# A change to a kernel

A Trainium2 kernel in raw Bass. Each change is traced through the code before it is run; then its result is given, and at the end why.

## The inputs

From the reference program:

~~~python
D_MODEL = 1024
BATCH = 1
SEQ = 256
DEPTH = 1
DEC_BATCH = 8
DEC_SEQ = 8
PAST_LEN = 2048
PAGE_SIZE = 128
N_BRANCH = 4
BRANCH_W = D_MODEL // 4
POOL_WINDOWS = (2, 4, 8, 16)
POOL_GROUPS = len(POOL_WINDOWS)
POOL_GW = BRANCH_W // POOL_GROUPS
POOL_HIST = max(POOL_WINDOWS) - 1
CONF_WIDTH = 31
CONF_HIST = CONF_WIDTH - 1
SCONV_WIDTH = 3
SCONV_HIST = SCONV_WIDTH - 1
CHUNK = 128
SGU_HEADS = 4
SGU_HW = BRANCH_W // SGU_HEADS
N_GROUPS = 4
EXPERTS_PER_GROUP = 8
N_EXPERTS = N_GROUPS * EXPERTS_PER_GROUP
TOP_K = 2
D_EXPERT = D_MODEL // 4
RMS_EPS = 1e-6
LN_EPS = 1e-5
COLS = (BRANCH_W, 2 * BRANCH_W, 3 * BRANCH_W, 2 * BRANCH_W, N_BRANCH * D_MODEL)
IN_COLS = sum(COLS)
SPLITS = [sum(COLS[:i + 1]) for i in range(len(COLS) - 1)]
kernel_name = 'hybrid_pool_conv_sgu_hmoe_step'
~~~

The reference program's inputs, by name, type and shape:

~~~text
x_prompt: float32 [1, 256, 1024]
x_sample: float32 [8, 8, 1024]
state_pool: float32 [1, 8, 15, 256]
state_conv: float32 [1, 8, 30, 256]
state_sconv: float32 [1, 8, 2, 256]
norm1_g: float32 [1, 1024]
w_in: float32 [1, 1024, 6144]
pool_w: float32 [1, 4, 64, 64]
pool_scale: float32 [1, 256]
conf_dw: float32 [1, 31, 256]
conf_dw_b: float32 [1, 256]
conf_ln_g: float32 [1, 256]
conf_ln_b: float32 [1, 256]
sconv_w: float32 [1, 3, 256]
sgu_ln_g: float32 [1, 256]
sgu_ln_b: float32 [1, 256]
sgu_ws: float32 [1, 4, 128, 128]
sgu_b: float32 [1, 4, 128]
w_branch: float32 [1, 4, 256, 1024]
w_out: float32 [1, 1024, 1024]
norm2_g: float32 [1, 1024]
router_g: float32 [1, 1024, 4]
router_g_b: float32 [1, 4]
router_e: float32 [1, 1024, 32]
router_e_b: float32 [1, 32]
w_gate: float32 [1, 32, 1024, 256]
w_up: float32 [1, 32, 1024, 256]
w_down: float32 [1, 32, 256, 1024]
final_g: float32 [1024]
~~~

## The kernel

This version passes the check below. Parts that the changes do not touch are left out, as marked.

~~~python
from contextlib import ExitStack
import concourse.bass as bass
from concourse import mybir
F32 = mybir.dt.float32
F32R = mybir.dt.float32r
I32 = mybir.dt.int32
ALU = mybir.AluOpType
ACT = mybir.ActivationFunctionType
AX_X = mybir.AxisListType.X
P = 128
D = 1024
KT = D // P
NPR, NB, NS = 256, 8, 8
NSM = NB * NS
T = NPR + NSM
TILES = ((0, 128), (128, 128), (256, 64))
NT = len(TILES)
BW = 256
# ... lines 19 to 23 left out
NG, EG = 4, 8
NE = NG * EG
PAIRS = NE // 2
QE = 4
QUADS = NE // QE
F = 256
FK = F // P
CAP = 64
QS = QE * CAP
CH = 256
N_PROJ = 2048 // CH
N_GATE = NBR * D // CH
N_OUT = D // CH
# ... lines 37 to 39 left out
TAIL = 96
# ... lines 41 to 47 left out
def build(nc, a, o):
# ... lines 49 to 52 left out
    def sem(name):
        if name not in sems:
            sems[name] = ctx.enter_context(nc.semaphore(name))
        return sems[name]
# ... lines 57 to 65 left out
    x_tok = sb("x_tok", [P, NT, D])
    ident = sb("ident", [P, P])
    before = sb("before", [P, P])
    ones = sb("ones", [P, P])
# ... lines 70 to 76 left out
    ss = sb("ss", [P, NT])
    ssc = sb("ssc", [P, NT, N_OUT])
    ms = sb("ms", [P, NT])
    root = sb("root", [P, NT])
# ... lines 81 to 84 left out
    banks = [ctx.enter_context(nc.psum_tensor(f"bank{i}", [P, 512], F32)) for i in range(8)]
    mixer = ExitStack()
    def pa(name, shape, dt=F32):
        return sb(name, shape, dt, mixer)
# ... lines 89 to 99 left out
    pext = pa("pext", [P, CT, EP])
    prm = pa("prm", [P, CT, NPRM])
    wsT = pa("wsT", [P, 4, P])
    wsS = pa("wsS", [NSM, 4, NSM])
    bS = pa("bS", [P, CT, P])
    pw = pa("pw", [P, CT, P])
    cext = pa("cext", [P, CT, EC])
    zext = pa("zext", [P, CT, ES])
    cacc = pa("cacc", [P, CT, T])
# ... lines 109 to 118 stand in the diff
    wh = [pa(f"wh{q}", [P, KT + CT, CH], F32R) for q in range(2)]
    wl = [pa(f"wl{q}", [P, KT + CT, CH], F32R) for q in range(2)]
    proj_flat = proj[:, :, :].rearrange("p k t -> p (k t)")
    xs = proj_flat[:, 0:NT * D].rearrange("p (t d) -> p t d", t=NT)
    junk = proj_flat[:, 4 * D:5 * D]
# ... lines 124 to 130 left out
    def pb(name, shape, dt=F32):
        return sb(name, shape, dt, moe)
    with nc.sbuf_tensor("xn2", [P, NT, D], F32) as xn2:
        pass
    yh = pb("yh", [P, 2, D], F32R)
# ... lines 136 to 142 stand in the diff
    gsh = pb("gsh", [P, NT, NG])
    geq = pb("geq", [P, NT, NG])
# ... lines 145 to 148 left out
    lem = pb("lem", [P, NT, NE])
    eqm = pb("eqm", [P, NT, NE])
    oh = [pb(f"oh{w}", [P, NT, NE]) for w in range(2)]
    topv = [pb(f"topv{w}", [P, NT]) for w in range(2)]
    tidx = pb("tidx", [P, NT])
    tw = [pb(f"tw{w}", [P, NT]) for w in range(2)]
    both = pb("both", [P, NT, NE])
# ... lines 156 to 161 stand in the diff
    ovs = pb("ovs", [P, 1])
# ... lines 163 to 168 stand in the diff
    slot_w = pb("slot_w", [P, 2])
    sg = [pb(f"sg{s}", [P, F]) for s in range(2)]
# ... lines 171 to 177 stand in the diff
    w_in3 = a["w_in"][0].rearrange("(k p) n -> p k n", p=P)
    w_out3 = a["w_out"][0].rearrange("(k p) n -> p k n", p=P)
# ... lines 180 to 189 left out
    def smp(ap):
        return ap[:, :, NPR:T].rearrange("p c (b s) -> p c b s", b=NB)
# ... lines 192 to 196 left out
    FIRST_OUT = N_PROJ + N_GATE
    ring = banks[0:3]
    psG = banks[3:5]
    psT = banks[5]
    psY = banks[6:8]
    BACK = [(t, half) for t in range(NT) for half in range(2)]
    IN_BANK = (0, 1, 2, 0)
    BACK_BANK = (1, 2, 0, 1, 2, 0)
    TURN_BANK = (1, 2)
    NORM_BANK = (banks[0], banks[1], banks[2], banks[6], banks[0], banks[1])
    block = ctx.enter_context(nc.Block())
    @block.sync
    def _(sp):
        for t, (_, n) in enumerate(TILES):
            sp.dma_start(x_tok[0:n, t, :], x_rows[t]).then_inc(x_in[t], 16)
            if t == 0:
                sp.dma_start(g1b[:, :], a["norm1_g"][0:1, :].to_broadcast([P, D])).then_inc(sem("g1_in"), 16)
# ... lines 214 to 240 left out
        for c in range(2, N_PROJ):
            sp.wait_ge(sem("lo_done"), 2 * (c - 1))
            load_plain(c)
            if c == 3:
                s2 = sem("small2_in")
                sp.dma_start(g2b[:, :], a["norm2_g"][0:1, :].to_broadcast([P, D])).then_inc(s2, 16)
                sp.dma_start(gfb[:, :], a["final_g"].rearrange("(u d) -> u d", u=1).to_broadcast([P, D])).then_inc(s2, 16)
# ... lines 248 to 250 left out
                sp.dma_start(rb[:, NG:NG + NE], a["router_e_b"][0:1, :].to_broadcast([P, NE])).then_inc(s2, 16)
                sp.dma_start(o["pool_s"][0, :, 0:HP - NS, :],
                             a["state_pool"][0, :, NS:HP, :]).then_inc(sem("out_dma"), 16)
                sp.dma_start(o["conv_s"][0, :, 0:HC - NS, :],
                             a["state_conv"][0, :, NS:HC, :]).then_inc(sem("out_dma"), 16)
        def load_branch(i, branch):
            for m in range(4):
                q = m % 2
                sp.wait_ge(sem("lo_done"), i * 8 + 2 * (N_PROJ + m - 1))
                sp.dma_start(raw[q][:, 0:KT, :],
                             w_in3[:, :, bass.ds(branch * D + (N_PROJ + m) * CH, CH)]).then_inc(raw_in[q], 16)
                sp.dma_start(raw[q][:, KT:KT + CT, :],
                             w_br3[:, bass.ds(branch * CT, CT), m * CH:(m + 1) * CH]).then_inc(wbr_in[q], 16)
        load_branch(0, ORDER[0])
        with sp.Fori(1, NBR - 1) as i:
            load_branch(i, i + 1)
        load_branch(NBR - 1, ORDER[3])
# ... lines 268 to 274 stand in the diff
                             v_tok[0:NSM, 2, :]).then_inc(sem("out_dma"), 16)
                sp.wait_ge(sem("tail_done"), 2)
                sp.dma_start(o["pool_p"][0, 0], tail_sb[32 - HP:32, 0, :]).then_inc(sem("out_dma"), 16)
                sp.dma_start(o["conv_p"][0, 0], tail_sb[32 - HC:32, 1, :]).then_inc(sem("out_dma"), 16)
# ... lines 279 to 288 stand in the diff
                sp.dma_start(wgu[s][j][:, 0, :, :], w_gate4[e]).then_inc(sem(f"wgu_in{s}"), 16)
                sp.dma_start(wgu[s][j][:, 1, :, :], w_up4[e]).then_inc(sem(f"wgu_in{s}"), 16)
# ... lines 291 to 297 stand in the diff
        sp.dma_start(o["pool_s"][0, :, HP - NS:HP, :],
                     tail_dram[0].rearrange("(b s) c -> b s c", b=NB)).then_inc(sem("out_dma"), 16)
        sp.dma_start(o["conv_s"][0, :, HC - NS:HC, :],
                     tail_dram[1].rearrange("(b s) c -> b s c", b=NB)).then_inc(sem("out_dma"), 16)
        sp.dma_start(o["sconv_s"][0],
                     tail_dram[2].rearrange("(b s) c -> b s c", b=NB)[:, NS - HS:NS, :]).then_inc(sem("out_dma"), 16)
        def load_quad(i):
            sp.wait_ge(sem("gu_mm"), i * 2 + 1)
            load_pair(i * 2 + 2, 0)
            if not isinstance(i, int):
                sp.wait_ge(sem("dn_mm"), i * 2)
                load_down(i * 2 + 1, 1)
            sp.wait_ge(sem("gu_mm"), i * 2 + 2)
            load_pair(i * 2 + 3, 1)
            sp.wait_ge(sem("dn_mm"), i * 2 + 1)
            load_down(i * 2 + 2, 0)
        load_quad(0)
        with sp.Fori(1, QUADS - 1) as i:
            load_quad(i)
        sp.wait_ge(sem("dn_mm"), PAIRS - 2)
        load_down(PAIRS - 1, 1)
        sp.wait_ge(sem("flag_ready"), 1)
        flag = sp.value_load(flag_i[0:1, 0:1], min_val=0, max_val=2 * T)
        with sp.If(flag > 0):
            with sp.Fori(0, NE) as e:
                sp.wait_ge(sem("ov_free"), e + 1)
                sp.dma_start(wgu[0][0][:, 0, :, :], w_gate4[e]).then_inc(sem("ov_in"), 16)
                sp.dma_start(wgu[0][0][:, 1, :, :], w_up4[e]).then_inc(sem("ov_in"), 16)
                sp.dma_start(wd[0][0][:, :, :], w_down4[e]).then_inc(sem("ov_in"), 16)
            sp.wait_ge(sem("ov_free"), NE + 1)
        for t, (_, n) in enumerate(TILES):
            sp.wait_ge(sem("y_done"), t + 1)
            sp.dma_start(y_rows[t], x_tok[0:n, t, :]).then_inc(sem("out_dma"), 16)
        sp.wait_ge(sem("out_dma"), 16 * (7 + 3 + NT))
    @block.gpsimd
    def _(pool):
# ... lines 334 to 354 left out
        def lo(c, q, kn):
            for h, rows in enumerate((slice(0, KH), slice(KH, kn))):
                pool.wait_ge(sem("hi_done"), c * 2 + (h + 1))
                g.tensor_tensor(wl[q][:, rows, :], raw[q][:, rows, :], wh[q][:, rows, :].bitcast(F32),
                                ALU.subtract).then_inc(sem("lo_done"), 1)
# ... lines 360 to 371 left out
        g.tensor_copy(rw[:, :, NG:NG + NE], re[:, :, :]).then_inc(sem("rw_done"), 1)
# ... lines 373 to 375 left out
        with pool.Fori(0, N_OUT // 2) as i:
            for q in range(2):
                lo(i * 2 + (FIRST_OUT + q), q, KT)
        pool.wait_ge(sem("wo_mm"), 1)
        g.iota(iog[:, :, :], pattern=[[0, NT], [1, NG]], base=-NG, channel_multiplier=0,
               allow_small_or_imprecise_dtypes=True)
        g.iota(ioe[:, :, :], pattern=[[0, NT], [1, NE]], base=-NE, channel_multiplier=0,
               allow_small_or_imprecise_dtypes=True)
# ... lines 384 to 393 stand in the diff
        pe.wait_ge(sem("const_done"), 3)
        for u in range(2 * NT):
            t, h = u // 2, u % 2
            n = TILES[t][1]
# ... lines 398 to 421 left out
        def split_product(out, wq, k0, kn, cols, mh, ml, m0, half=None):
            for k in range(kn):
                if k == KH and half is not None:
                    pe.wait_ge(sem("lo_done"), half)
# ... lines 426 to 478 left out
        def v_mix():
            pe.wait_ge(sem("v_tok_done"), 2)
            pe.wait_ge(sem("wsS_in"), 16 * NB)
# ... lines 482 to 528 left out
        def out_tile(c, t):
            q = c % 2
            t0, n = TILES[t]
# ... lines 532 to 534 left out
            for k in range(KT):
                if c == 0 and t == 0 and k % 2 == 0:
                    pe.wait_ge(sem("mg_lo"), k // 2 + 1)
                if t == 0 and k % KH == 0:
                    pe.wait_ge(sem("lo_done"), 2 * (FIRST_OUT + c) + k // KH + 1)
# ... lines 540 to 543 left out
            last.then_inc(sem("wo_mm"), 1)
# ... lines 545 to 551 left out
        def logits(t):
            t0, n = TILES[t]
# ... lines 554 to 566 left out
        pe.wait_ge(sem("wo_add"), NT * (N_OUT - 1))
# ... lines 568 to 577 left out
        for t in range(NT):
            for u in range(t + 1):
                last = mm(banks[6][:, t * NE:(t + 1) * NE], (before if u == t else ones)[:, :], both[:, u, :],
                          start=(u == 0), stop=(u == t))
        last.then_inc(sem("cum_mm"), 1)
        pe.wait_ge(sem("ovs_done"), 1)
        mm(banks[6][:, 256:257], ones[:, :], ovs[:, :], start=True, stop=True).then_inc(sem("ovs_mm"), 1)
        def rows_in(i):
            pe.wait_ge(sem("g_built"), i + 1)
            for u in range(4):
                if not (isinstance(i, int) and i == 0):
                    if u == 0:
                        pe.wait_ge(sem("xg_done"), i * 4)
                    elif u == 3:
                        pe.wait_ge(sem("xg_done"), i * 4 + 1)
                elif u == 3:
                    pe.wait_ge(sem("xg_done"), 1)
# ... lines 595 to 611 stand in the diff
            pe.wait_ge(sem("xg_done"), i * 4 + 4)
            pe.wait_ge(sem(f"wgu_in{s}"), i * 64 + 64)
            if not (isinstance(p, int) and p < 2):
                pe.wait_ge(sem("h_done"), p - 1)
            for k in range(KT):
                for j in range(2):
                    q = 64 * j
                    last = mm(psG[s][q:q + 64, :].rearrange("p (w f) -> p w f", w=2),
                              xgT[:, k, (2 * s + j) * CAP:(2 * s + j + 1) * CAP],
                              wgu[s][j][:, :, k, :], start=(k == 0), stop=(k == KT - 1), tile_position=(0, q))
            last.then_inc(sem("gu_mm"), 1)
        def turn_hidden(p, s, i):
            pe.wait_ge(sem("h_done"), p + 1)
            pe.wait_ge(sem("cw_ev"), i + 1)
            if not (isinstance(p, int) and p == 0):
                pe.wait_ge(sem("hte_done"), p)
            for k in range(FK):
                last = tr(psT[:, k * P:(k + 1) * P], hh[s][:, k:F:FK], ident[:, :])
            last.then_inc(sem("ht_mm"), 1)
        def down(p, s, i):
            pe.wait_ge(sem("hte_done"), p + 1)
            pe.wait_ge(sem(f"wd_in{s}"), i * 32 + 32)
            if not (isinstance(p, int) and p == 0):
                pe.wait_ge(sem("yl_done"), p * 2)
            for half in range(2):
                for k in range(FK):
                    for j in range(2):
                        q = 64 * j
                        last = mm(psY[half][q:q + 64, :], hhT[s][:, k, q:q + 64],
                                  wd[s][j][:, k, half * 512:(half + 1) * 512],
                                  start=(k == 0), stop=(k == FK - 1), tile_position=(0, q))
            last.then_inc(sem("dn_mm"), 1)
        def back(i, after):
            pe.wait_ge(sem("yl_done"), i * 4 + 4)
            pe.wait_ge(sem("st_ev"), i * 2 + 2)
            for u, (t, half) in enumerate(BACK):
                t0, n = TILES[t]
                if u >= 3:
                    pe.wait_ge(sem("sc_add"), i * 6 + (u - 2))
                elif after == "rows":
                    pe.wait_ge(sem("xg_done"), i * 4 + (10 + u))
                out = ring[BACK_BANK[u]][0:n, :]
                for m in range(2):
                    for y, first in ((yh, True), (yl, False)):
                        last = mm(out, slot_tok[:, m, t0:t0 + n], y[:, m, half * 512:(half + 1) * 512],
                                  start=(m == 0 and first), stop=(m == 1 and not first))
                last.then_inc(sem("sc_mm"), 1)
        def turn_slots(i):
            pe.wait_ge(sem("gs_built"), i + 1)
            for m in range(2):
                if isinstance(i, int) and i == 0:
                    pe.wait_ge(sem("xg_done"), 4 + 2 + m)
                else:
                    pe.wait_ge(sem("sc_add"), i * 6)
                for t, (t0, n) in enumerate(TILES):
                    last = tr(ring[TURN_BANK[m]][:, t0:t0 + n],
                              onehot_s[0:n, t, 2 * m:2 * m + 2, :].rearrange("p e c -> p (e c)").bitcast(F32),
                              ident[0:n, 0:n])
                last.then_inc(sem("st_mm"), 1)
        def quad(i):
            first, end = isinstance(i, int) and i == 0, isinstance(i, int) and i == QUADS - 1
            if not first:
                turn_hidden(i * 2 - 1, 1, i)
# ... lines 675 to 691 stand in the diff
        quad(0)
        with pe.Fori(1, QUADS - 1) as i:
# ... lines 694 to 700 stand in the diff
            with pe.Fori(0, NE) as e:
                pe.wait_ge(sem("ov_in"), e * 48 + 48)
                for t, (t0, n) in enumerate(TILES):
                    pe.wait_ge(sem("ov_acc"), e * NT + (t + 1))
                    for k in range(KT):
                        last = mm(psG[0][0:n, :].rearrange("p (w f) -> p w f", w=2), xn2T[:, k, t0:t0 + n],
                                  wgu[0][0][:, :, k, :], start=(k == 0), stop=(k == KT - 1))
                    last.then_inc(sem("ov_gu"), 1)
                    pe.wait_ge(sem("ov_h"), e * NT + (t + 1))
                    for k in range(FK):
                        last = tr(psT[:, k * P:(k + 1) * P], hh[0][:, k:F:FK], ident[:, :])
                    last.then_inc(sem("ov_ht"), 1)
                    pe.wait_ge(sem("ov_hte"), e * NT + (t + 1))
                    for half in range(2):
                        for k in range(FK):
                            last = mm(psY[half][0:n, :], hhT[0][:, k, 0:n],
# ... lines 717 to 723 stand in the diff
        def load_table(n, func):
            f(unread[:, n:n + 1], epsb[:, :], func)
        act.wait_ge(sem("const_done"), 1)
        load_table(0, ACT.Sqrt)
        for t, (_, n) in enumerate(TILES):
# ... lines 729 to 731 left out
            f(junk[0:n, :], x_tok[0:n, t, :], ACT.Square, accum_out=ss[0:n, t:t + 1]).then_inc(sem("x_sq"), 1)
            act.wait_ge(sem("x_ms"), t + 1)
            f(root[:, t:t + 1], ms[:, t:t + 1], ACT.Sqrt).then_inc(sem("x_root"), 1)
        def hi(c, q, kn):
            act.wait_ge(raw_in[q], (c - q) // 2 * 16 + 16 if isinstance(c, int) else c * 8 + (16 - 8 * q))
# ... lines 737 to 739 left out
            for rows in (slice(0, KH), slice(KH, kn)):
                f(wh[q][:, rows, :], raw[q][:, rows, :], ACT.Copy).then_inc(sem("hi_done"), 1)
        def rows_high(t):
            t0, n = TILES[t]
# ... lines 744 to 756 left out
        for c in range(N_PROJ):
# ... lines 758 to 761 left out
            if c == 1:
                act.wait_ge(sem("prep_done"), 3)
                act.wait_ge(sem("const_done"), 6)
                for b in range(NB):
                    act.dma_start(wsS[b * NS:(b + 1) * NS, :, b * NS:(b + 1) * NS],
                                  wsT[0:NS, :, 0:NS]).then_inc(sem("wsS_in"), 16)
# ... lines 768 to 781 left out
        def norm_rows_out(t):
            t0, n = TILES[t]
# ... lines 784 to 786 left out
        def square(n):
            act.wait_ge(sem("ln_cent"), n)
            f(sqb[:, :, :], (vn if n == 1 else cacc)[:, :, :], ACT.Square).then_inc(sem("ln_sq"), 1)
        def sqrt(n):
# ... lines 791 to 793 left out
            f(lnr[:, :], banks[7][:, 0:T], ACT.Sqrt, bias=epsb[:, 0:1]).then_inc(sem("ln_root"), 1)
# ... lines 795 to 841 left out
        def part_square(c, t):
# ... lines 843 to 846 left out
            f(sq_out[0:n, :], x_tok[0:n, t, c * CH:(c + 1) * CH], ACT.Square,
              accum_out=ssc[0:n, t, c:c + 1]).then_inc(sem("n2_sq"), 1)
        for c in range(N_OUT - 1):
            for t in range(NT):
                part_square(c, t)
            if c < 2:
                hi(FIRST_OUT + 2 + c, c, KT)
        for t in range(NT):
            part_square(N_OUT - 1, t)
            act.wait_ge(sem("n2_ms"), t + 1)
            f(root[:, t:t + 1], ms[:, t:t + 1], ACT.Sqrt).then_inc(sem("n2_root"), 1)
# ... lines 858 to 864 stand in the diff
        act.wait_ge(sem("tdiff_done"), 1)
        f(ex[:, :], tidx[:, :], ACT.Exp).then_inc(sem("rt_exp"), 1)
        def rows_out(i):
            for u in range(4):
                act.wait_ge(sem("ga_mm"), i * 4 + (u + 1))
                f(xgT[:, 2 * u:2 * u + 2, :], ring[IN_BANK[u]][:, :].rearrange("p (k c) -> p k c", k=2),
                  ACT.Copy).then_inc(sem("xg_done"), 1)
        def silu(p, s):
            act.wait_ge(sem("gu_mm"), p + 1)
            if not (isinstance(p, int) and p < 2):
                act.wait_ge(sem("h_done"), p - 1)
            f(sg[s][:, :], psG[s][:, 0:F], ACT.Silu).then_inc(sem("sg_done"), 1)
        def y_high(p, s):
            act.wait_ge(sem("dn_mm"), p + 1)
            for half in range(2):
                f(yh[:, s, half * 512:(half + 1) * 512], psY[half][:, :], ACT.Copy).then_inc(sem("yh_done"), 1)
        def slots_out(i):
            for m in range(2):
                act.wait_ge(sem("st_mm"), i * 2 + (m + 1))
                f(slot_tok[:, m, :], ring[TURN_BANK[m]][:, 0:T], ACT.Copy).then_inc(sem("st_ev"), 1)
        def quad(i):
            first, end = isinstance(i, int) and i == 0, isinstance(i, int) and i == QUADS - 1
# ... lines 887 to 904 stand in the diff
            with act.Fori(0, NE) as e:
# ... lines 906 to 911 stand in the diff
                load_table(3, ACT.Sqrt)
            act.wait_ge(sem("sc_add"), 6 * (QUADS - 1) + 2 * t + 2)
            if t:
                act.wait_ge(sem("f_sq"), t)
            f(junk2[0:n, :], x_tok[0:n, t, :], ACT.Square, accum_out=ss[0:n, t:t + 1]).then_inc(sem("f_sq"), 1)
        for t in range(NT):
            act.wait_ge(sem("f_ms"), t + 1)
            f(root[:, t:t + 1], ms[:, t:t + 1], ACT.Sqrt).then_inc(sem("f_root"), 1)
    @block.vector
    def _(dve):
        v = nc.vector
        own = Steps(dve, "dve_step")
        def scale(t, sums, name):
            v.tensor_scalar(ms[:, t:t + 1], sums, 1.0 / D, RMS_EPS, ALU.mult, ALU.add).then_inc(sem(name + "_ms"), 1)
            dve.wait_ge(sem(name + "_root"), t + 1)
            own.step(v.reciprocal(rstd[:, t:t + 1], root[:, t:t + 1]))
            own.last()
        for t, (_, n) in enumerate(TILES):
# ... lines 930 to 935 left out
        for u in range(2 * NT):
            t, h = u // 2, u % 2
            t0, n = TILES[t]
            dve.wait_ge(sem("xT_hi"), u + 1)
            v.tensor_tensor(xl[:, 4 * h:4 * h + 4, t0:t0 + n],
                            banks[u][:, :].rearrange("p (k c) -> p k c", c=P)[:, :, 0:n],
                            xh[:, 4 * h:4 * h + 4, t0:t0 + n].bitcast(F32), ALU.subtract).then_inc(sem("xT_lo"), 1)
# ... lines 943 to 983 left out
        v.tensor_tensor(vn[:, :, :], vn[:, :, :], proj[:, 0:2, :], ALU.subtract).then_inc(sem("pool_ready"), 1)
# ... lines 985 to 999 left out
        for ct, part in conv_parts:
            v.tensor_scalar(acc_view(cacc, ct, part), tap_view(cext, LC, HC, ct, part, 0),
                            prm[:, ct, PRM["dw"]:PRM["dw"] + 1], prm[:, ct, PRM["dwb"]:PRM["dwb"] + 1],
                            ALU.mult, ALU.add).then_inc(conv, 1)
        def tap(k):
            for n, (ct, part) in enumerate(conv_parts):
                dve.wait_ge(conv, k * 4 + (n - 3))
                acc = acc_view(cacc, ct, part)
                v.scalar_tensor_tensor(acc, tap_view(cext, LC, HC, ct, part, k), prm[:, ct, bass.ds(k, 1)], acc,
                                       ALU.mult, ALU.add).then_inc(conv, 1)
        def br_low(n, val):
            dve.wait_ge(sem("br_hi"), n + 1)
            v.tensor_tensor(brl[:, n * CT:(n + 1) * CT, :], val, brh[:, n * CT:(n + 1) * CT, :].bitcast(F32),
                            ALU.subtract).then_inc(sem("br_ready"), 1)
# ... lines 1014 to 1020 left out
        def merge(i, j):
# ... lines 1022 to 1030 left out
            v.tensor_tensor(merged[:, j, :], merged[:, j, :], prod[j % 2][:, :], ALU.add).then_inc(sem("mg_add"), 1)
        def center(src, dst):
            mean = banks[6][:, 0:T].unsqueeze(1).to_broadcast([P, CT, T])
            v.tensor_tensor(dst, src, mean, ALU.subtract).then_inc(sem("ln_cent"), 1)
# ... lines 1035 to 1075 left out
        v.tensor_copy(v_tok[:, 0:2, :], banks[6][:, :].rearrange("p (t c) -> p t c", t=2)).then_inc(sem("v_tok_done"), 1)
        v.tensor_copy(v_tok[0:NSM, 2, :], banks[7][0:NSM, 0:BW]).then_inc(sem("v_tok_done"), 1)
# ... lines 1078 to 1082 left out
        for ct in range(CT):
# ... lines 1084 to 1086 left out
            v.tensor_tensor(proj[:, 14 + ct, NPR:T].rearrange("p (b s) -> p b s", b=NB),
                            banks[6 + ct][:, NPR:T].rearrange("p (b s) -> p b s", b=NB),
                            bS[:, ct, 0:NS].unsqueeze(1).to_broadcast([P, NB, NS]), ALU.add).then_inc(sem("mix_read"), 1)
# ... lines 1090 to 1109 left out
        v.tensor_copy(tail_sb[:, 0:2, :], banks[6][0:TAIL, :].rearrange("p (x c) -> p x c", x=2)).then_inc(sem("tail_done"), 1)
        v.tensor_copy(tail_sb[:, 2, :], banks[7][0:TAIL, 0:BW]).then_inc(sem("tail_done"), 1)
# ... lines 1112 to 1116 left out
        def merged_low(n):
            dve.wait_ge(sem("mg_hi"), n + 1)
            v.tensor_tensor(brl[:, 2 * n:2 * n + 2, :], merged[:, 2 * n:2 * n + 2, :],
                            brh[:, 2 * n:2 * n + 2, :].bitcast(F32), ALU.subtract).then_inc(sem("mg_lo"), 1)
# ... lines 1121 to 1126 left out
        def norm_rows_out(t):
            t0, n = TILES[t]
# ... lines 1129 to 1131 left out
        for c in range(N_OUT):
            for t, (_, n) in enumerate(TILES):
                dve.wait_ge(sem("wo_mm"), NT * c + t + 1)
                xc = x_tok[0:n, t, c * CH:(c + 1) * CH]
                v.tensor_tensor(xc, xc, banks[3 * (c % 2) + t][0:n, 0:CH], ALU.add).then_inc(sem("wo_add"), 1)
                if c == N_OUT - 1:
                    dve.wait_ge(sem("n2_sq"), NT * c + t + 1)
                    own.step(v.tensor_reduce(ss[0:n, t:t + 1], ssc[0:n, t, :], axis=AX_X, op=ALU.add))
                    own.last()
                    scale(t, ss[:, t:t + 1], "n2")
                    if t == 0:
                        dve.wait_ge(sem("small2_in"), 16 * N_SMALL2)
                    v.scalar_tensor_tensor(xn2[0:n, t, :], x_tok[0:n, t, :], rstd[0:n, t:t + 1], g2b[0:n, :],
                                           ALU.mult, ALU.mult).then_inc(sem("n2_done"), 1)
# ... lines 1146 to 1151 stand in the diff
        def wide(x, n):
            return x.unsqueeze(2).to_broadcast([P, NT, n])
        dve.wait_ge(sem("lg_mm"), NT)
        dve.wait_ge(sem("moe_const"), 1)
        logits = banks[7][:, 0:NT * 64].rearrange("p (t c) -> p t c", t=NT)[:, :, 0:NG + NE]
        v.tensor_tensor(lgt[:, 0:2, :], logits[:, 0:2, :], rb[:, :].unsqueeze(1).to_broadcast([P, 2, NG + NE]), ALU.add)
        op(v.tensor_tensor(lgt[0:NSM, 2, :], logits[0:NSM, 2, :], rb[0:NSM, :], ALU.add))
        op(v.tensor_reduce(gmax[:, :], lgt[:, :, 0:NG], axis=AX_X, op=ALU.max))
        v.tensor_tensor(gsh[:, :, :], lgt[:, :, 0:NG], wide(gmax[:, :], NG), ALU.subtract).then_inc(sem("gsh_done"), 1)
# ... lines 1161 to 1180 left out
        v.tensor_tensor(both[:, :, :], oh[0][:, :, :], oh[1][:, :, :], ALU.add).then_inc(sem("both_done"), 1)
        v.tensor_tensor(tidx[:, :], topv[1][:, :], topv[0][:, :], ALU.subtract).then_inc(sem("tdiff_done"), 1)
        dve.wait_ge(sem("rt_exp"), 2)
        op(v.tensor_reduce(psel[:, :], gex[:, :, :], axis=AX_X, op=ALU.add))
        v.reciprocal(psel[:, :], psel[:, :])
        op(v.tensor_scalar(tw[0][:, :], ex[:, :], 1.0, None, ALU.add))
        op(v.reciprocal(tw[0][:, :], tw[0][:, :]))
        op(v.tensor_tensor(tw[0][:, :], tw[0][:, :], psel[:, :], ALU.mult))
        op(v.tensor_tensor(tw[1][:, :], tw[0][:, :], ex[:, :], ALU.mult))
# ... lines 1190 to 1199 stand in the diff
            v.tensor_tensor(out[:, :, :, :], pos[:, :, bass.ds(i * QE, QE)].unsqueeze(3).to_broadcast([P, NT, QE, CAP]),
# ... lines 1201 to 1207 stand in the diff
        dve.wait_ge(sem("ovs_mm"), 1)
# ... lines 1209 to 1217 stand in the diff
                dve.wait_ge(sem("ht_mm"), p - 1)
            v.scalar_tensor_tensor(hh[s][:, :], sg[s][:, :], slot_w[:, s:s + 1],
                                   psG[s][:, F:2 * F], ALU.mult, ALU.mult).then_inc(sem("h_done"), 1)
        def hidden_T(p, s):
            dve.wait_ge(sem("ht_mm"), p + 1)
            v.tensor_copy(hhT[s][:, :, :], psT[:, 0:FK * P].rearrange("p (k c) -> p k c", k=FK)).then_inc(sem("hte_done"), 1)
        def y_low(p, s):
            for half in range(2):
                dve.wait_ge(sem("yh_done"), p * 2 + (half + 1))
                cols = slice(half * 512, (half + 1) * 512)
                v.tensor_tensor(yl[:, s, cols], psY[half][:, :], yh[:, s, cols].bitcast(F32),
                                ALU.subtract).then_inc(sem("yl_done"), 1)
        def add_back(i, u):
            t, half = BACK[u]
# ... lines 1232 to 1238 stand in the diff
                hidden_T(i * 2 - 1, 1)
                dve.wait_ge(sem("st_mm"), i * 2)
            one_hot(onehot_s, i, "gs_built")
            if not end:
                dve.wait_ge(sem("cw_mm"), i + 1)
                one_hot(onehot, i + 1, "g_built")
            dve.wait_ge(sem("cw_ev"), i + 1)
# ... lines 1246 to 1252 stand in the diff
                weights_out(i + 1)
# ... lines 1254 to 1259 stand in the diff
        with dve.Fori(1, QUADS - 1) as i:
# ... lines 1261 to 1270 stand in the diff
                dve.wait_ge(sem("ov_acc"), e * NT + 1)
                v.tensor_copy(ov_cw[:, :], cwo[:, :, e]).then_inc(sem("ov_cw"), 1)
                dve.wait_ge(sem("ov_cw"), e + 1)
                for t, (_, n) in enumerate(TILES):
                    dve.wait_ge(sem("ov_sg"), e * NT + (t + 1))
                    v.scalar_tensor_tensor(hh[0][0:n, :], sg[0][0:n, :], ov_cw[0:n, t:t + 1],
                                           psG[0][0:n, F:2 * F], ALU.mult, ALU.mult).then_inc(sem("ov_h"), 1)
                    dve.wait_ge(sem("ov_ht"), e * NT + (t + 1))
                    v.tensor_copy(hhT[0][:, :, 0:n],
                                  psT[:, 0:FK * P].rearrange("p (k c) -> p k c", k=FK)[:, :, 0:n]).then_inc(sem("ov_hte"), 1)
                    dve.wait_ge(sem("ov_dn"), e * NT + (t + 1))
# ... lines 1282 to 1287 stand in the diff
            dve.wait_ge(sem("f_sq"), t + 1)
            scale(t, ss[:, t:t + 1], "f")
            v.scalar_tensor_tensor(x_tok[0:n, t, :], x_tok[0:n, t, :], rstd[0:n, t:t + 1], gfb[0:n, :],
                                   ALU.mult, ALU.mult).then_inc(sem("y_done"), 1)
    ctx.close()
_INS = ['x_prompt', 'x_sample', 'state_pool', 'state_conv', 'state_sconv', 'norm1_g', 'w_in', 'pool_w', 'pool_scale',
# ... lines 1294 to 1316 left out
~~~

## The check

Each version is built for the chip and then run in the instruction-level simulator with its race detector on. The run must end, and the outputs must be finite and agree with the reference within bounds. A version can fail by a data race, a semaphore race, a deadlock, NaN or inf, wrong values, a read of memory that it has not written, or a refusal by the build. The simulator fills memory that was never written with NaN and refuses most reads of bytes that still belong to an earlier tile.

## Change 1, to the kernel above

~~~diff
--- before.py
+++ after.py
@@ -109,10 +109,10 @@
     vn = pa("vn", [P, CT, T])
     sqb = pa("sqb", [P, CT, T])
     lnr = pa("lnr", [P, T])
+    v_tok = pa("v_tok", [P, NT, BW])
+    tail_sb = pa("tail_sb", [TAIL, 3, BW])
     sig = [pa(f"sig{q}", [P, T]) for q in range(2)]
     prod = [pa(f"prod{q}", [P, T]) for q in range(2)]
-    v_tok = pa("v_tok", [P, NT, BW])
-    tail_sb = pa("tail_sb", [TAIL, 3, BW])
     brh = pa("brh", [P, NBR * CT, T], F32R)
     brl = pa("brl", [P, NBR * CT, T], F32R)
     raw = [pa(f"raw{q}", [P, KT + CT, CH]) for q in range(2)]
@@ -136,7 +136,7 @@
     yl = pb("yl", [P, 2, D], F32R)
     xn2T = pb("xn2T", [P, KT, T])
     xnh = pb("xnh", [P, NT, D], F32R)
-    xnl = pb("xnl", [P, NT, D], F32R)
+    xnl = pb("xnl", [P, 2, D], F32R)
     lgt = pb("lgt", [P, NT, NG + NE])
     iog = pb("iog", [P, NT, NG])
     ioe = pb("ioe", [P, NT, NE])
@@ -156,6 +156,7 @@
     pos = pb("pos", [P, NT, NE])
     over = pb("over", [P, NT, NE])
     cwt = pb("cwt", [P, NT, NE])
+    cwr = pb("cwr", [P, NT, 2, NE], F32R)
     cwo = pb("cwo", [P, NT, NE])
     rtmp = pb("rtmp", [P, NT, NE])
     slot_no = pb("slot_no", [P, CAP])
@@ -163,6 +164,7 @@
     flag_i = pb("flag_i", [P, 1], I32)
     ov_cw = pb("ov_cw", [P, NT])
     ex = pb("ex", [P, NT])
+    wgu = [[pb(f"wgu0{j}", [P, 2, KT, F]) for j in range(2)]]
     onehot = pb("onehot", [P, NT, QE, CAP], F32R)
     onehot_s = pb("onehot_s", [P, NT, QE, CAP], F32R)
     slot_tok = pb("slot_tok", [P, 2, T], F32R)
@@ -171,7 +173,7 @@
     hh = [pb(f"hh{s}", [P, F]) for s in range(2)]
     hhT = [pb(f"hhT{s}", [P, FK, P]) for s in range(2)]
     xgT = pb("xgT", [P, KT, QS])
-    wgu = [[pb(f"wgu{s}{j}", [P, 2, KT, F]) for j in range(2)] for s in range(2)]
+    wgu.append([pb(f"wgu1{j}", [P, 2, KT, F]) for j in range(2)])
     wd = [[pb(f"wd{s}{j}", [P, FK, D]) for j in range(2)] for s in range(2)]
     junk2 = xgT[:, :, :].rearrange("p k t -> p (k t)")[:, 0:D]
     moe.close()
@@ -268,7 +270,7 @@
         for c in range(FIRST_OUT, FIRST_OUT + N_OUT):
             sp.wait_ge(sem("lo_done"), 2 * (c - 1))
             load_plain(c)
-            if c == FIRST_OUT + 1:
+            if c == FIRST_OUT:
                 sp.wait_ge(sem("v_tok_done"), 2)
                 sp.dma_start(o["sguv_p"][0, 0], v_tok[:, 1, :]).then_inc(sem("out_dma"), 16)
                 sp.dma_start(o["sguv_s"][0].rearrange("b s c -> (b s) c"),
@@ -279,10 +281,6 @@
                 sp.dma_start(o["sconv_p"][0, 0], tail_sb[32 - HS:32, 2, :]).then_inc(sem("out_dma"), 16)
                 sp.dma_start(tail_dram.rearrange("x r c -> r x c"),
                              tail_sb[32:TAIL, :, :]).then_inc(sem("tail_out"), 16)
-        sp.wait_ge(sem("wo_mm"), NT * N_OUT)
-        sp.wait_ge(sem("out_dma"), 16 * 7)
-        sp.wait_ge(sem("tail_out"), 16)
-        sp.wait_ge(sem("wsS_in"), 16 * NB)
         def load_pair(p, s):
             for j in range(2):
                 e = p * 2 + j
@@ -291,7 +289,12 @@
         def load_down(p, s):
             for j in range(2):
                 sp.dma_start(wd[s][j][:, :, :], w_down4[p * 2 + j]).then_inc(sem(f"wd_in{s}"), 16)
+        sp.wait_ge(sem("mg_lo"), 4)
+        sp.wait_ge(sem("out_dma"), 16 * 7)
+        sp.wait_ge(sem("tail_out"), 16)
+        sp.wait_ge(sem("wsS_in"), 16 * NB)
         load_pair(0, 0)
+        sp.wait_ge(sem("wo_mm"), NT * N_OUT)
         load_pair(1, 1)
         load_down(0, 0)
         load_down(1, 1)
@@ -384,10 +387,9 @@
         g.iota(slot_no[:, :], pattern=[[1, CAP]], base=0, channel_multiplier=0,
                allow_small_or_imprecise_dtypes=True)
         g.memset(lgt[:, :, :], 0.0).then_inc(sem("moe_const"), 1)
-        for t, (_, n) in enumerate(TILES):
-            pool.wait_ge(sem("xn_hi"), t + 1)
-            g.tensor_tensor(xnl[0:n, t, :], xn2[0:n, t, :], xnh[0:n, t, :].bitcast(F32),
-                            ALU.subtract).then_inc(sem("xn_lo"), 1)
+        for t in range(2):
+            pool.wait_ge(sem("xn_hi"), t + 2)
+            g.tensor_tensor(xnl[:, t, :], xn2[:, t, :], xnh[:, t, :].bitcast(F32), ALU.subtract).then_inc(sem("xn_lo"), 1)
     @block.tensor
     def _(pe):
         mm, tr = nc.tensor.matmul, nc.tensor.transpose
@@ -595,17 +597,17 @@
                 for j in range(2):
                     k = 2 * u + j
                     out = ring[IN_BANK[u]][:, j * QS:(j + 1) * QS]
-                    for t, (_, n) in enumerate(TILES):
-                        slots = onehot[0:n, t, :, :].rearrange("p e c -> p (e c)")
-                        mm(out, xnh[0:n, t, k:D:KT], slots, start=(t == 0), stop=False)
-                        last = mm(out, xnl[0:n, t, k:D:KT], slots, start=False, stop=(t == NT - 1))
+                    for t, rows in ((0, xnh), (0, xnl), (1, xnh), (1, xnl), (2, xnh)):
+                        last = mm(out, rows[:, t, k:D:KT], onehot[:, t, :, :].rearrange("p e c -> p (e c)"),
+                                  start=(t == 0 and rows is xnh), stop=(t == 2))
                 last.then_inc(sem("ga_mm"), 1)
         def weights_in(i):
-            pe.wait_ge(sem("cwt_done"), 1)
+            pe.wait_ge(sem("cwr_done"), 2)
             for m in range(2):
                 for t, (_, n) in enumerate(TILES):
-                    slots = onehot[0:n, t, 2 * m:2 * m + 2, :].rearrange("p e c -> p (e c)").bitcast(F32)
-                    last = mm(psT[:, 256 + 2 * m:258 + 2 * m], slots, cwt[0:n, t, bass.ds(i * QE + 2 * m, 2)],
+                    slots = onehot[0:n, t, 2 * m:2 * m + 2, :].rearrange("p e c -> p (e c)")
+                    last = mm(psT[:, 256 + 4 * m:260 + 4 * m].rearrange("p (w e) -> p w e", w=2), slots,
+                              cwr[0:n, t, :, bass.ds(i * QE + 2 * m, 2)],
                               start=(t == 0), stop=(t == NT - 1))
             last.then_inc(sem("cw_mm"), 1)
         def gate_up(p, s, i):
@@ -675,17 +677,24 @@
             gate_up(i * 2, 0, i)
             if not first:
                 down(i * 2 - 1, 1, i - 1)
-            gate_up(i * 2 + 1, 1, i)
-            turn_hidden(i * 2, 0, i)
             if not end:
+                gate_up(i * 2 + 1, 1, i)
+                turn_hidden(i * 2, 0, i)
                 rows_in(i + 1)
                 pe.wait_ge(sem("hte_done"), i * 2 + 1)
                 weights_in(i + 1)
+            else:
+                turn_hidden(i * 2, 0, i)
             if not first:
                 back(i - 1, None if end else "rows")
+            if end:
+                turn_slots(i)
+                gate_up(i * 2 + 1, 1, i)
             down(i * 2, 0, i)
-            turn_slots(i)
-        pe.wait_ge(sem("xn_lo"), NT)
+            if not end:
+                turn_slots(i)
+        pe.wait_ge(sem("xn_lo"), 2)
+        pe.wait_ge(sem("xn_lo_s"), 1)
         rows_in(0)
         weights_in(0)
         pe.wait_ge(sem("flag_ready"), 1)
@@ -694,7 +703,6 @@
             quad(i)
         quad(QUADS - 1)
         turn_hidden(PAIRS - 1, 1, QUADS - 1)
-        down(PAIRS - 1, 1, QUADS - 1)
         flag = pe.value_load(flag_i[0:1, 0:1], min_val=0, max_val=2 * T)
         with pe.If(flag > 0):
             pe.wait_ge(sem("ov_free"), 1)
@@ -717,7 +725,24 @@
                                       wd[0][0][:, k, half * 512:(half + 1) * 512],
                                       start=(k == 0), stop=(k == FK - 1))
                     last.then_inc(sem("ov_dn"), 1)
-        back(QUADS - 1, None)
+        def back_part(u, m):
+            t, half = BACK[u]
+            t0, n = TILES[t]
+            for y, first in ((yh, True), (yl, False)):
+                last = mm(banks[u][0:n, :], slot_tok[:, m, t0:t0 + n], y[:, m, half * 512:(half + 1) * 512],
+                          start=(m == 0 and first), stop=(m == 1 and not first))
+            return last
+        pe.wait_ge(sem("yl_done"), PAIRS * 2 - 2)
+        pe.wait_ge(sem("st_ev"), QUADS * 2)
+        pe.wait_ge(sem("sc_add"), 6 * (QUADS - 1))
+        for u in range(5):
+            back_part(u, 0)
+        down(PAIRS - 1, 1, QUADS - 1)
+        pe.wait_ge(sem("yl_done"), PAIRS * 2)
+        for u in range(6):
+            if u == 5:
+                back_part(u, 0)
+            back_part(u, 1).then_inc(sem("sc_mm"), 1)
     @block.scalar
     def _(act):
         f = nc.scalar.activation
@@ -858,7 +883,8 @@
             if t:
                 norm_rows_out(t - 1)
         norm_rows_out(2)
-        for t, (_, n) in enumerate(TILES):
+        for t in (2, 0, 1):
+            n = TILES[t][1]
             f(xnh[0:n, t, :], xn2[0:n, t, :], ACT.Copy).then_inc(sem("xn_hi"), 1)
         act.wait_ge(sem("gsh_done"), 1)
         f(gex[:, :, :], gsh[:, :, :], ACT.Exp).then_inc(sem("rt_exp"), 1)
@@ -887,18 +913,21 @@
             silu(i * 2, 0)
             if not first:
                 y_high(i * 2 - 1, 1)
+            if end:
+                slots_out(i)
             silu(i * 2 + 1, 1)
             if not end:
                 rows_out(i + 1)
             y_high(i * 2, 0)
-            slots_out(i)
+            if not end:
+                slots_out(i)
         rows_out(0)
-        act.wait_ge(sem("xn_lo"), NT)
+        act.wait_ge(sem("xn_lo"), 2)
+        act.wait_ge(sem("xn_lo_s"), 1)
         quad(0)
         with act.Fori(1, QUADS - 1) as i:
             quad(i)
         quad(QUADS - 1)
-        y_high(PAIRS - 1, 1)
         act.wait_ge(sem("flag_ready"), 1)
         flag = act.value_load(flag_i[0:1, 0:1], min_val=0, max_val=2 * T)
         with act.If(flag > 0):
@@ -906,6 +935,7 @@
                 for t, (_, n) in enumerate(TILES):
                     act.wait_ge(sem("ov_gu"), e * NT + (t + 1))
                     f(sg[0][0:n, :], psG[0][0:n, 0:F], ACT.Silu).then_inc(sem("ov_sg"), 1)
+        y_high(PAIRS - 1, 1)
         for t, (_, n) in enumerate(TILES):
             if t == 0:
                 act.wait_ge(sem("sg_done"), PAIRS)
@@ -1146,6 +1176,8 @@
                     if t:
                         norm_rows_out(t - 1)
         norm_rows_out(2)
+        dve.wait_ge(sem("xn_hi"), 1)
+        v.tensor_tensor(xnh[64:128, 2, :], xn2[0:64, 2, :], xnh[0:64, 2, :].bitcast(F32), ALU.subtract).then_inc(sem("xn_lo_s"), 1)
         def op(ins):
             own.step(ins)
             own.last()
@@ -1190,10 +1222,16 @@
         op(v.tensor_tensor(cwt[:, :, :], oh[0][:, :, :], wide(tw[0][:, :], NE), ALU.mult))
         op(v.tensor_tensor(rtmp[:, :, :], oh[1][:, :, :], wide(tw[1][:, :], NE), ALU.mult))
         v.tensor_tensor(cwt[:, :, :], cwt[:, :, :], rtmp[:, :, :], ALU.add).then_inc(sem("cwt_done"), 1)
+        def weight_halves():
+            dve.wait_ge(sem("cwt_done"), 1)
+            v.tensor_copy(cwr[:, :, 0, :], cwt[:, :, :]).then_inc(sem("cwr_done"), 1)
+            dve.wait_ge(sem("cwr_done"), 1)
+            v.tensor_tensor(cwr[:, :, 1, :], cwt[:, :, :], cwr[:, :, 0, :].bitcast(F32), ALU.subtract).then_inc(sem("cwr_done"), 1)
         dve.wait_ge(sem("cum_mm"), 1)
         cum = banks[6][:, 0:NT * NE].rearrange("p (t e) -> p t e", t=NT)
         op(v.scalar_tensor_tensor(pos[:, :, :], cum, 1.0, both[:, :, :], ALU.add, ALU.mult))
         op(v.tensor_scalar(pos[:, :, :], pos[:, :, :], 1.0, None, ALU.subtract))
+        op(v.tensor_copy(pos[64:128, 2, :], pos[0:64, 2, :]))
         op(v.tensor_scalar(over[:, :, :], pos[:, :, :], 9.0, 1000.0, ALU.is_ge, ALU.mult))
         op(v.tensor_tensor(pos[:, :, :], pos[:, :, :], over[:, :, :], ALU.add))
         def one_hot(out, i, done):
@@ -1201,7 +1239,10 @@
                             slot_no[:, :].unsqueeze(1).unsqueeze(1).to_broadcast([P, NT, QE, CAP]),
                             ALU.is_equal).then_inc(sem(done), 1)
         one_hot(onehot, 0, "g_built")
-        op(v.tensor_scalar(over[:, :, :], pos[:, :, :], float(CAP), None, ALU.is_ge))
+        weight_halves()
+        v.memset(over[64:128, 2, :], 0.0)
+        v.tensor_scalar(over[:, 0:2, :], pos[:, 0:2, :], float(CAP), None, ALU.is_ge)
+        op(v.tensor_scalar(over[0:64, 2, :], pos[0:64, 2, :], float(CAP), None, ALU.is_ge))
         v.tensor_reduce(ovs[:, :], over[:, :, :].rearrange("p t e -> p (t e)"), axis=AX_X, op=ALU.add).then_inc(sem("ovs_done"), 1)
         dve.wait_ge(sem("cwt_done"), 1)
         op(v.tensor_tensor(cwo[:, :, :], cwt[:, :, :], over[:, :, :], ALU.mult))
@@ -1209,9 +1250,9 @@
         v.tensor_copy(flag_i[0:1, :], banks[6][0:1, 256:257]).then_inc(sem("flag_ready"), 1)
         def weights_out(i):
             dve.wait_ge(sem("cw_mm"), i + 1)
-            w2 = psT[:, 256:260].rearrange("p (m e) -> p m e", m=2)
-            v.tensor_copy(slot_w[0:64, :], w2[0:64, :, 0])
-            v.tensor_copy(slot_w[64:128, :], w2[64:128, :, 1]).then_inc(sem("cw_ev"), 1)
+            w2 = psT[:, 256:264].rearrange("p (m w e) -> p m w e", m=2, w=2)
+            v.tensor_reduce(slot_w[0:64, :], w2[0:64, :, :, 0], axis=AX_X, op=ALU.add)
+            v.tensor_reduce(slot_w[64:128, :], w2[64:128, :, :, 1], axis=AX_X, op=ALU.add).then_inc(sem("cw_ev"), 1)
         def hidden(p, s):
             dve.wait_ge(sem("sg_done"), p + 1)
             if not (isinstance(p, int) and p < 2):
@@ -1232,7 +1273,8 @@
             n = TILES[t][1]
             dve.wait_ge(sem("sc_mm"), i * 6 + (u + 1))
             xc = x_tok[0:n, t, half * 512:(half + 1) * 512]
-            v.tensor_tensor(xc, xc, ring[BACK_BANK[u]][0:n, :], ALU.add).then_inc(sem("sc_add"), 1)
+            bank = banks[u] if isinstance(i, int) and i == QUADS - 1 else ring[BACK_BANK[u]]
+            v.tensor_tensor(xc, xc, bank[0:n, :], ALU.add).then_inc(sem("sc_add"), 1)
         def quad(i):
             first, end = isinstance(i, int) and i == 0, isinstance(i, int) and i == QUADS - 1
             if not first:
@@ -1246,7 +1288,8 @@
             hidden(i * 2, 0)
             if not first:
                 y_low(i * 2 - 1, 1)
-            hidden(i * 2 + 1, 1)
+            if not end:
+                hidden(i * 2 + 1, 1)
             hidden_T(i * 2, 0)
             if not end:
                 dve.wait_ge(sem("h_done"), i * 2 + 2)
@@ -1254,6 +1297,8 @@
             if not first:
                 for u in range(6):
                     add_back(i - 1, u)
+            if end:
+                hidden(i * 2 + 1, 1)
             y_low(i * 2, 0)
         weights_out(0)
         quad(0)
@@ -1261,10 +1306,10 @@
             quad(i)
         quad(QUADS - 1)
         hidden_T(PAIRS - 1, 1)
-        y_low(PAIRS - 1, 1)
         dve.wait_ge(sem("flag_ready"), 1)
         flag = dve.value_load(flag_i[0:1, 0:1], min_val=0, max_val=2 * T)
         with dve.If(flag > 0):
+            dve.wait_ge(sem("sc_add"), 6 * (QUADS - 1))
             v.memset(ovs[:, :], 0.0).then_inc(sem("ov_free"), 1)
             v.memset(ov_cw[:, :], 0.0).then_inc(sem("ov_acc"), 1)
             with dve.Fori(0, NE) as e:
@@ -1282,6 +1327,7 @@
                     v.tensor_tensor(x_tok[0:n, t, 0:512], x_tok[0:n, t, 0:512], psY[0][0:n, :], ALU.add)
                     v.tensor_tensor(x_tok[0:n, t, 512:D], x_tok[0:n, t, 512:D], psY[1][0:n, :], ALU.add).then_inc(sem("ov_acc"), 1)
                 v.memset(ovs[:, :], 0.0).then_inc(sem("ov_free"), 1)
+        y_low(PAIRS - 1, 1)
         for u in range(6):
             add_back(QUADS - 1, u)
         for t, (_, n) in enumerate(TILES):
~~~

### Trace

1. Hunks in order.
- `v_tok`, `tail_sb` move ahead of `sig`, `prod`.
- `xnl` shrinks to two tiles; `cwr` is new; `wgu[0]` moves before `onehot`, `wgu[1]` stays late.
- SP: the v_tok/tail stores move to `c == FIRST_OUT`; `load_pair(0, 0)` waits on `mg_lo` 4 and precedes the `wo_mm` wait.
- Pool: two `xnl` tiles, `xn_hi` t+2.
- PE: `rows_in` uses five full-height products; `weights_in` uses `cwr`, columns 256:264 of psT; the last quad is reordered; `down(PAIRS - 1, ...)` moves behind the overflow block; the last back uses `back_part` on banks 0 to 5.
- ACT: tile 2 first in `xnh`; `slots_out` earlier at the end; the last `y_high` is after the If.
- DVE: `xnh[64:128, 2]` gets the low half; `pos` is copied down; `weight_halves`; `over` in pieces; `weights_out` reduces; `add_back` bank choice; `hidden(15)` later; the last `y_low` is after the If, with a new `sc_add` wait inside the If.

2. Memory move. May `wgu[0]` land on live mixer bytes, such as `brh`, `brl`, `wh`, `wl` or `raw`, while the output product runs? SP waits on `mg_lo` 4, `out_dma` 16*7, `tail_out` 16 and `wsS_in`, which cover the merge, v_tok, tail_sb and wsS. Whether 32 KiB of `wgu[0]` ends before `brh` depends on left-out allocations, so the total cannot be formed. The moved pair shows the intent only, and the question stays open.

3. Row halves. `xnh` tile 2 rows 0:64 come from ACT first, so `xn_hi` 1. DVE waits for 1 and writes rows 64:128. Its two inputs both start at partition 0, so they share a quadrant. Pool needs `xn_hi` 2 and 3 for tiles 0 and 1. PE waits on `xn_lo` 2 and `xn_lo_s` 1. Every row that the five products read has a writer.

4. Selection rows. `pos[64:128, 2]` is copied from rows 0:64 before `over` and `one_hot`, so high and low halves choose the same slots. `over[64:128, 2]` is then set to 0.0, so the overflow count is not doubled. The three writes to `over` are on one strict FIFO queue, and `op` waits on the last before the reduce.

5. Weights. `cwr` half 0 is written, `cwr_done` 1 is waited on, and half 1 follows for `cwr_done` 2, which PE waits for. The output is [w, e] per m at 256+4m, and `w2` reads m, w, e in the same layout. Reducing over w gives hi + lo. PE reads only 0:n rows of `cwr`, so the extra rows of tile 2 do not matter to its products. psT reads are fenced by `cw_ev` in `turn_hidden`.

6. Last quad, i = 7. Is there a cycle?
- PE: turn_hidden(13), gate_up(14), down(13), turn_hidden(14), back(6), turn_slots(7), gate_up(15), down(14).
- turn_hidden(14) needs `h_done` 15, from `hidden(14)`, which DVE issues before the adds.
- back(6) needs `yl_done` 28 and `st_ev` 14, both available after y_low(13).
- DVE adds need `sc_mm` 37 to 42; turn_slots(7) needs `sc_add` 42; ACT then copies the slots, and silu(15) needs `gu_mm` 16.
- DVE hidden(15) needs `sg_done` 16; y_low(14) needs `yh_done` 30.
Each wait is met by an earlier item, so no cycle appears.

7. Is the overflow block run with these inputs? The context line is `op(v.tensor_scalar(over[:, :, :], pos[:, :, :], 9.0, 1000.0, ALU.is_ge, ALU.mult))`: positions from 9 up gain 1000 and then pass `CAP` = 64. There are 320 tokens with TOP_K 2, so 640 choices over 32 experts, an average of 20. At most 32*9 = 288 choices fit. At least 352 overflow, so `flag > 0` holds and all engines enter the block.

8. Entry to the block. DVE waits on `sc_add` 42, then gives `ov_free` 1 after hidden_T(15) and y_low(14). SP reloads `wgu[0][0]` and `wd[0][0]`; down(14) is done because y_low(14) needed it. Pair 15 stays in hhT[1] and wd[1], which the block does not touch. yh, yl and slot_tok are untouched too.

9. Exit of the block, last trip e = 31, t = 2. PE waits on `ov_acc` 31*3+3 = 96, runs gate/up, waits on `ov_h` 96 and `ov_hte` 96, writes `psY[half][0:n, :]` and increments `ov_dn` to 96. DVE then waits on `ov_dn` 96 and reads `psY[0][0:n, :]` and `psY[1][0:n, :]` into x_tok, raising `ov_acc` to 97. Who waits for 97? The hunk goes from `last.then_inc(sem("ov_dn"), 1)` straight to `def back_part`. On PE nothing does.

10. PE after the block: `yl_done` 30, already reached by y_low(14); `st_ev` 16, reached in quad 7; `sc_add` 42, reached before the block. Ten matmuls go to banks 0 to 4. Then `down(PAIRS - 1, 1, QUADS - 1)` waits for `hte_done` 16, given before the block, `wd_in1` 256, loaded before it, and `yl_done` 30. All are old. It writes `psY[0][q:q + 64, :]` and `psY[1]`, the very banks DVE reads in step 9. No chain leads from those two reads to this write; the ten matmuls only give time. Previously `down(15)` came before the block, and the final back used only the ring, so this pairing is new.

11. Could another link order it? The DVE memset raising `ov_free` to 33 is waited on by SP alone. `y_low(15)` comes after the reads but needs `dn_mm` 16, so it follows `down`. The PE `with pe.If` and Fori contain no cross-engine wait. The Trainium skill's page "PSUM — Partial Sum Buffer" says a TensorE write and a VectorE access to one bank and quadrant at the same time are not arbitrated and must be guarded by a semaphore.

12. Other banks after the block: bank 3 (psG[0]) was last read before `ov_h` 96, bank 5 (psT) before `ov_hte` 96, and bank 4 by hidden(15) before `ov_free`. PE has waited for all three. Only psY is exposed.

13. Weighing: the overflow branch is certain, and the missing order between DVE's last psY reads and PE's `down(15)` writes holds on every schedule. The layout question of step 2 remains only possible. The forecast is a data race on banks 6 and 7.

Verdict before the run: it fails with a data race (chance of passing: 5 in 100).

### Result

The version failed with a data race.

~~~text
PsumBankConflict: PSUM bank conflict (core 0): DVE READ(bank6) and the earlier PE WRITE(bank6) both use PSUM bank 6, partitions 0-31, and nothing orders them: the earlier instruction is PE instruction #4108 and engine DVE is only synchronized with PE instructions through #4095.
Prior Instruction I-2823 :  PE Matmult out=[dt.float32@bank6_set:[[512, 64], [1, 512]]] in=[dt.float32@wd10_set+1024:[[2048, 128], [1, 512]], dt.float32@hhT1_set+128:[[256, 128], [1, 64]]] start_tensor_calc=False stop_tensor_calc=True tile_size=(128, 64) tile_position=(0, 0) 
Current Instruction I-4252 : DVE TensorTensor wait:S[ov_dn]>=R[DVE_tmp_4245] out=[dt.float32@x_tok_set+2048:[[3072, 64], [1, 512]]] in=[dt.float32@x_tok_set+2048:[[3072, 64], [1, 512]], dt.float32@bank6_set:[[512, 64], [1, 512]]] op=AluOpType.add 
~~~

## Trying a fix

Steps 9 and 10 found this. DVE's I-4252 is the t = 2 read of `psY[0]`, PE's I-2823 (#4108) the `down(15)` write from `wd10` and `hhT1`. PE must wait for `ov_acc` 97 inside its If; outside, a skipped block would deadlock.

~~~diff
--- before.py
+++ after.py
@@ -726,4 +726,5 @@
                                       start=(k == 0), stop=(k == FK - 1))
                     last.then_inc(sem("ov_dn"), 1)
+            pe.wait_ge(sem("ov_acc"), NE * NT + 1)
         def back_part(u, m):
             t, half = BACK[u]
~~~

The first `memset` gives `ov_acc` 1 and the 96 tile passes bring it to 97, each counted on the add that reads `psY[1]`, behind the `psY[0]` read on DVE's queue. So `down(15)` follows every read of banks 6 and 7. DVE reaches 97 without needing anything later from PE, so no cycle forms. The remaining risk is a hidden fault, such as the bank 3 to 5 reuse or wrong values; the printed waits speak against it. Chance of passing: 86 in 100.

The patched version passed the check.

The pass confirms that `ov_acc` 97, awaited inside the If, orders `down(15)` behind both psY reads. It cures the fault and keeps the change. One detail of the try is wrong: the first `memset` in DVE's block, of `ovs`, gives `ov_free` 1, and the second, of `ov_cw`, gives `ov_acc` 1; the count of 97 holds. It gives up one overlap: the ten `back_part` matmuls on banks 0 to 4 now also wait for reads of banks 6 and 7 that they do not touch. The path with `flag` 0, where step 7's arithmetic does not lead, was not exercised, and the patched version was not run on a chip.

## Why change 1 failed

The rule that decides is the check's: a TensorE write and a VectorE read of one PSUM bank and quadrant need an order between them. The PSUM page of step 11 gives the reason, since the chip does not arbitrate such a collision.

Before the change, `down` and `y_low` of pair 15 stood ahead of the block, and the final `back` wrote only ring banks. Whether the accesses would overlap on a chip, with ten 512-column matmuls between them, was not run.

The trace in hindsight. The forecast was right, by the reported cause, and steps 9 and 10 decided it. Recounted, 31*3+3 = 96, 7*32+32 = 256 and 640-288 = 352 hold.

Step 11 is false in "contain no cross-engine wait": the block waits on `ov_free`, `ov_in`, `ov_acc`, `ov_h` and `ov_hte`. The true fact is that the last of these, `ov_hte` 96, is met before the psY reads. The conclusion stands.

Step 2 rested on left-out allocations. The patched version keeps that layout and the early `load_pair(0, 0)`, and it passed, so the check finds no fault there; which bytes `wgu[0]` covers cannot be formed from the printed lines. The message also confirms step 7 in that the block was run, since its DVE read waits on `ov_dn` and so stands inside the overflow block. Step 7 is false in "all engines enter the block": SP, PE, ACT and DVE have one, and Pool's code has none after its `xnl` writes. The conclusion does not rest on Pool.

To carry over. When a PSUM write is moved from before a conditional block to after it, check that the write is ordered, by a wait or a chain of waits, after the block's last reads of that bank and quadrant by other engines. Its waits inside the block may all be met before that read.
